# A change to a kernel

A Trainium2 kernel in Tile. Each change is traced through the code before it is run; then its result is given, and at the end why.

## The inputs

From the reference program:

~~~python
D_MODEL = 2048
BATCH = 1
SEQ = 256
DEPTH = 2
N_MIXERS = 3
HEAD_DIM = 64
ROPE_DIM = HEAD_DIM // 4
ROPE_THETA = 500000.0
NORM_EPS = 1e-5
A_HEADS = D_MODEL // HEAD_DIM
A_KV_HEADS = A_HEADS // 8
A_GROUP = A_HEADS // A_KV_HEADS
A_WIDTH = A_HEADS * HEAD_DIM
A_KV_WIDTH = A_KV_HEADS * HEAD_DIM
A_IN = 2 * A_WIDTH + 2 * A_KV_WIDTH
A_WINDOW = 128
A_QBLOCK = 128
B_HEADS = D_MODEL // HEAD_DIM
B_KV_GROUPS = 4
B_GROUP = B_HEADS // B_KV_GROUPS
B_WIDTH = B_HEADS * HEAD_DIM
B_KV_WIDTH = B_KV_GROUPS * HEAD_DIM
B_N_BRANCH = 3
B_IN = 2 * B_WIDTH + 6 * B_KV_WIDTH + B_N_BRANCH * B_HEADS
CMP_BLOCK = 32
CMP_STRIDE = 16
CMP_HIDDEN = 4 * HEAD_DIM
SLC_BLOCK = 64
SLC_TOPK = 16
B_WINDOW = 512
B_QBLOCK = 64
WIN_QBLOCK = 128
C_WIDTH = D_MODEL
C_IN = 4 * C_WIDTH
CONV_WIDTH = 3
N_A = (DEPTH + 2) // N_MIXERS
N_B = (DEPTH + 1) // N_MIXERS
N_C = DEPTH // N_MIXERS
kernel_name = "hybrid_swa_nsa_shortconv_trunk"
~~~

The reference program's inputs, by name, type and shape:

~~~text
x: float32 [1, 256, 2048]
positions: int32 [1, 256]
norm_w: float32 [2, 2048]
final_norm_w: float32 [2048]
a_w_in: float32 [1, 2048, 4608]
a_sinks: float32 [1, 32]
a_w_out: float32 [1, 2048, 2048]
b_w_in: float32 [1, 2048, 5728]
b_cmp_k_pos: float32 [1, 32, 64]
b_cmp_k_w1: float32 [1, 2048, 256]
b_cmp_k_w2: float32 [1, 256, 64]
b_cmp_v_pos: float32 [1, 32, 64]
b_cmp_v_w1: float32 [1, 2048, 256]
b_cmp_v_w2: float32 [1, 256, 64]
b_w_out: float32 [1, 2048, 2048]
c_w_in: float32 [0, 2048, 8192]
c_conv_w: float32 [0, 3, 2048]
c_w_out: float32 [0, 2048, 2048]
~~~

## The kernel

This version passes the check below.

~~~python
import heapq
import math
from collections import deque
from contextlib import ExitStack
import numpy as np
import concourse.bass as bass
import concourse.tile as tile
from concourse import mybir
from concourse._compat import with_exitstack
F32 = mybir.dt.float32
F32R = mybir.dt.float32r
I32 = mybir.dt.int32
AF = mybir.ActivationFunctionType
OP = mybir.AluOpType
AX = mybir.AxisListType
P = 128
D = 2048
KT = D // P
NT = 2
S = NT * P
NG = 4
HPG = 8
HD = 64
NB = 512
EPS = 1e-5
NEG = -3.0e38
FIRST, LAST = 1 << 20, -(1 << 20)
FLOOR = -1.0e38
NC_CMP = 15
CH = 256
KEYS_B = 2 * S + 16
INV_FREQ = [1.0, 0.1939227432012558, 0.03760603070259094, 0.007292664609849453,
            0.0014142135623842478, 0.00027424818836152554, 5.3182957344688475e-05,
            1.0313385246263351e-05]
MAGIC = 12582912.0
TWO_PI = (6.28125, 0.0019350051879882812, 3.019916050561733e-07)
def _sliced_shape(shape, idx):
    idx = idx if isinstance(idx, tuple) else (idx,)
    out, box, d = [], [], 0
    for i in idx:
        if i is None:
            out.append(1)
            continue
        n = shape[d]
        d += 1
        if isinstance(i, slice):
            r = range(*i.indices(n))
            out.append(len(r))
            box.append((r[0], r[-1] + 1))
        else:
            box.append((i, i + 1))
    return tuple(out) + tuple(shape[d:]), tuple(box)
def _rearranged_shape(shape, pattern, kw):
    def parse(side):
        groups, cur = [], None
        for tok in side.replace("(", " ( ").replace(")", " ) ").split():
            if tok == "(":
                cur = []
            elif tok == ")":
                groups.append(cur)
                cur = None
            elif cur is None:
                groups.append([tok])
            else:
                cur.append(tok)
        return groups
    lhs, rhs = (parse(s) for s in pattern.split("->"))
    size = dict(kw)
    for group, n in zip(lhs, shape):
        free = [a for a in group if a not in size]
        known = math.prod(size[a] for a in group if a in size)
        for a in free:
            size[a] = n // known
    return tuple(math.prod(size[a] for a in g) for g in rhs)
class View:
    def __init__(self, base, steps, shape, dtype, box):
        self.base, self.steps, self.shape, self.dtype, self.box = base, steps, tuple(shape), dtype, box
    def _with(self, step, shape=None, dtype=None, box=None):
        return View(self.base, self.steps + (step,), shape or self.shape, dtype or self.dtype, box or self.box)
    def __getitem__(self, idx):
        shape, box = _sliced_shape(self.shape, idx)
        return self._with(lambda a: a[idx], shape, box=None if self.steps else box)
    def rearrange(self, pattern, **kw):
        return self._with(lambda a: a.rearrange(pattern, **kw), _rearranged_shape(self.shape, pattern, kw))
    def bitcast(self, dt):
        return self._with(lambda a: a.bitcast(dt), dtype=dt)
    def to_broadcast(self, shape):
        return self._with(lambda a: a.to_broadcast(shape), shape)
    def strides(self, ap):
        return self._with(lambda a: bass.AP(tensor=a.tensor, offset=a.offset, ap=[a.ap[0]] + ap),
                          (self.shape[0],) + tuple(n for _, n in ap))
    def resolve(self):
        a = self.base.real()
        for step in self.steps:
            a = step(a)
        return a
class Tile(View):
    def __init__(self, plan, pool, shape, dtype, tag, name, bufs, psum):
        super().__init__(self, (), shape, dtype, None)
        self.pool, self.tag, self.name, self.bufs, self.psum = pool, tag, name, bufs, psum
        self.accesses, self.tile, self.left, self.made = [], None, 0, False
        ring = plan.rings.setdefault((id(pool), tag), [])
        self.before = ring[-1] if ring else None
        self.old = ring[-bufs] if len(ring) >= bufs else None
        ring.append(self)
    def real(self):
        if not self.made:
            if self.before is not None:
                self.before.real()
            self.made = True
            self.tile = self.pool.tile(list(self.shape), self.dtype, tag=self.tag, name=self.name, bufs=self.bufs)
        return self.tile
class Ring:
    def __init__(self, plan, pool, psum=False):
        self.plan, self.pool, self.psum = plan, pool, psum
    def tile(self, shape, dtype, name, tag=None, bufs=1):
        return Tile(self.plan, self.pool, shape, dtype, tag or name, name, bufs, self.psum)
class Engine:
    def __init__(self, plan, name, real):
        self.plan, self.name, self.real = plan, name, real
    def __getattr__(self, method):
        return lambda *args, **kw: self.plan.record(self, method, args, kw)
class Op:
    pass
def _overlap(a, b):
    return a is None or b is None or all(x[0] < y[1] and y[0] < x[1] for x, y in zip(a, b))
def _price(eng, method, args, kw, out, ins):
    n = math.prod(out.shape[1:]) if out is not None else 0
    if eng == "PE":
        lhs = args[1] if len(args) > 1 else kw["lhsT"]
        r = lhs.dtype == F32R
        if method == "transpose":
            return (out.shape[-1] * (1 if r else 2) / 2.4 + 2, 0)
        if r:
            return (max(n, 256) / 2.4 + 2, 0)
        return (n * (4 if out.shape[0] > 64 else 2) / 2.4 + 2, 0)
    if method == "dma_start":
        return (1050 if eng == "POOL" else 60, 2200)
    ptrs = sum(isinstance(kw.get(k), View) for k in ("scale", "bias", "scalar", "scalar1"))
    ptrs += sum(isinstance(a, View) and math.prod(a.shape[1:]) == 1 and n > 2 for a in args[1:])
    psum = any(v.base.psum for v in ins)
    if eng == "ACT":
        return (0.833 * n + (51 if psum else 93) + 93 * ptrs + (93 if "accum_out" in kw else 0), 0)
    if eng == "DVE":
        fast = method in ("tensor_copy", "tensor_scalar") and not psum
        m = max(n, *(math.prod(v.shape[1:]) for v in ins)) if ins else n / 2
        return ((0.52 if fast else 1.042) * m + 69 + 61 * ptrs + 10, 0)
    return (1.667 * n + 185 + (300 if kw.get("op") == OP.pow else 0), 0)
class Plan:
    LATENCY = {"PE": 220, "ACT": 150, "DVE": 150, "POOL": 150, "SP": 0}
    SLACK = {"PE": 400, "ACT": 0, "DVE": 0, "POOL": 0, "SP": 0}
    BYTES_NS = 350.0
    def __init__(self):
        self.rings, self.ops, self.early = {}, [], 0
    def record(self, eng, method, args, kw):
        operands = list(enumerate(args)) + list(kw.items())
        outs = [a for n, a in operands if isinstance(a, View) and n in (0, "out", "accum_out")]
        ins = [a for n, a in operands if isinstance(a, View) and n not in (0, "out", "accum_out")]
        op = Op()
        op.i, op.eng, op.early = len(self.ops), eng.name, self.early
        op.deps, op.order = set(), set()
        def emit():
            def real(a):
                return a.resolve() if isinstance(a, View) else a
            return getattr(eng.real, method)(*[real(a) for a in args], **{k: real(a) for k, a in kw.items()})
        op.emit = emit
        for vs, writes in ((ins, False), (outs, True)):
            for v in vs:
                b = v.base
                if not b.accesses:
                    if b.old is not None:
                        op.deps.update(a[0] for a in b.old.accesses)
                    if b.before is not None and b.before.accesses:
                        op.order.add(b.before.accesses[0][0])
                else:
                    op.order.add(b.accesses[0][0])
                for j, box, wrote, who in b.accesses:
                    if ((writes or wrote) and _overlap(v.box, box)) or (b.psum and who != eng.name):
                        op.deps.add(j)
        for vs, writes in ((ins, False), (outs, True)):
            for v in vs:
                v.base.accesses.append((op.i, v.box, writes, eng.name))
        op.bases = {id(v.base): v.base for v in ins + outs}.values()
        for b in op.bases:
            b.left += 1
        op.deps.discard(op.i)
        op.order.discard(op.i)
        big = [v for v in outs if v is not kw.get("accum_out")]
        op.cost, op.tail = _price(eng.name, method, args, kw, big[0] if big else None, ins)
        op.bytes = 0
        if method == "dma_start":
            v = (outs + ins)[0]
            op.bytes = 4 * math.prod(v.shape)
        self.ops.append(op)
        return op
    def order(self):
        ops = self.ops
        users = [[] for _ in ops]
        left = [0] * len(ops)
        ready = [0.0] * len(ops)
        for op in ops:
            left[op.i] = len(op.deps) + len(op.order)
            for d in op.deps:
                users[d].append((op.i, True))
            for d in op.order:
                users[d].append((op.i, False))
        free = dict.fromkeys(self.LATENCY, 0.0)
        waiting = {e: [] for e in free}
        able = {e: [] for e in free}
        events, dma_free = [0.0], 0.0
        for op in ops:
            if not left[op.i]:
                heapq.heappush(waiting[op.eng], (0.0, op.i))
        started = []
        while events:
            t = heapq.heappop(events)
            moved = True
            while moved:
                moved = False
                for e in free:
                    if free[e] > t:
                        continue
                    while waiting[e] and waiting[e][0][0] <= t:
                        i = heapq.heappop(waiting[e])[1]
                        heapq.heappush(able[e], (i - ops[i].early, i))
                    if not able[e]:
                        if waiting[e]:
                            heapq.heappush(events, waiting[e][0][0])
                        continue
                    i = heapq.heappop(able[e])[1]
                    op = ops[i]
                    op.start = t
                    end = t + op.cost
                    free[e] = end
                    if op.bytes:
                        dma_free = max(dma_free, end + 700) + op.bytes / self.BYTES_NS
                        end = dma_free + 1500
                    heapq.heappush(events, free[e])
                    started.append((t, i))
                    moved = True
                    for u, data in users[i]:
                        o = ops[u]
                        at = t
                        if data:
                            at = end + (0 if o.eng == op.eng and not op.bytes
                                        else self.LATENCY[op.eng] + self.SLACK[o.eng])
                        ready[u] = max(ready[u], at)
                        left[u] -= 1
                        if not left[u]:
                            heapq.heappush(waiting[o.eng], (ready[u], u))
                            heapq.heappush(events, max(t, ready[u]))
        assert len(started) == len(ops)
        self.length = max(op.start + op.cost for op in ops)
        return [ops[i] for _, i in started]
    def emit(self):
        for op in self.order():
            op.emit()
            for b in op.bases:
                b.left -= 1
                if not b.left:
                    b.tile = None
@with_exitstack
def trunk(ctx: ExitStack, tc: tile.TileContext, x, positions, norm_w, final_norm_w,
          a_w_in, a_sinks, a_w_out, b_w_in, kc_pos, kc_w1, kc_w2, vc_pos, vc_w1, vc_w2,
          b_w_out, consts, out):
    nc = tc.nc
    plan = Plan()
    PE, ACT, DVE, POOL, SP = (Engine(plan, n, e) for n, e in (
        ("PE", nc.tensor), ("ACT", nc.scalar), ("DVE", nc.vector), ("POOL", nc.gpsimd), ("SP", nc.sync)))
    sb = Ring(plan, ctx.enter_context(tc.tile_pool(name="sb", bufs=1)))
    pp = Ring(plan, ctx.enter_context(tc.tile_pool(name="pp", bufs=1, space=bass.MemoryType.PSUM)), psum=True)
    ctx.enter_context(tc.manual_schedule())
    def acc_bank(name):
        return pp.tile([P, NB], F32, tag="acc", name=name, bufs=3)
    def s_bank(name):
        return pp.tile([P, NB], F32, tag="s", name=name, bufs=2)
    def t_bank(name, dt=F32):
        return pp.tile([P, 4, P], dt, tag="t", name=name, bufs=2)
    def dram(ap, off, pattern):
        return bass.AP(tensor=ap.tensor, offset=ap.offset + off, ap=pattern)
    def copy(out, in_, scale=1.0):
        ACT.activation(out, in_, AF.Copy, scale=scale)
    pos_i = sb.tile([P, NT], I32, name="pos_i")
    POOL.dma_start(pos_i, dram(positions, 0, [[1, P], [P, NT]]))
    cst = sb.tile([P, P + 8], F32, name="cst")
    SP.dma_start(cst, dram(consts, 0, [[CW, P], [1, P + 8]]))
    ident = cst[:, 0:P]
    xt = [sb.tile([P, D], F32, name=f"x{t}") for t in range(NT)]
    for h in range(2):
        for t in range(NT):
            SP.dma_start(xt[t][:, h * 1024:(h + 1) * 1024],
                         dram(x, t * P * D + h * 1024, [[D, P], [1, 1024]]))
        if h == 0:
            nw = sb.tile([32, 512], F32, tag="q32", name="nw", bufs=2)[:, 0:P]
            SP.dma_start(nw, dram(norm_w, 0, [[P, 32], [1, P]]))
    sinks = sb.tile([P, 32], F32, name="sinks")
    POOL.dma_start(sinks, dram(a_sinks, 0, [[0, P], [1, 32]]))
    identr = sb.tile([P, P], F32R, name="identr")
    DVE.tensor_copy(identr, ident)
    nhalf = sb.tile([P, 1], F32, name="nhalf")
    DVE.memset(nhalf, -0.5)
    posf = sb.tile([P, NT], F32, name="posf")
    DVE.tensor_copy(posf, pos_i)
    ang = sb.tile([P, NT, 8], F32, name="ang")
    for t in range(NT):
        DVE.tensor_scalar(ang[:, t], cst[:, P:P + 8], posf[:, t:t + 1], None, op0=OP.mult)
    red = sb.tile([P, 2, NT, 8], F32, name="red")
    rnd = sb.tile([P, 2, NT, 8], F32, name="rnd")
    for i, shift in enumerate((0.0, 0.25)):
        DVE.tensor_scalar(rnd[:, i], ang, 1.0 / (2.0 * math.pi), shift, op0=OP.mult, op1=OP.add)
        DVE.tensor_scalar(rnd[:, i], rnd[:, i], MAGIC, None, op0=OP.add)
        DVE.tensor_scalar(rnd[:, i], rnd[:, i], -MAGIC, None, op0=OP.add)
        src = ang
        for c in TWO_PI:
            DVE.scalar_tensor_tensor(red[:, i], rnd[:, i], -c, src, op0=OP.mult, op1=OP.add)
            src = red[:, i]
        if i:
            DVE.tensor_scalar(red[:, i], red[:, i], math.pi / 2, None, op0=OP.add)
    lim = float(np.nextafter(np.float32(math.pi), np.float32(0)))
    DVE.tensor_scalar(red, red, lim, -lim, op0=OP.min, op1=OP.max)
    cs = sb.tile([P, NT, 2, 8], F32, name="cs")
    sn = sb.tile([P, NT, 2, 8], F32, name="sn")
    ACT.activation(sn[:, :, 1, :], red[:, 0], AF.Sin)
    ACT.activation(cs[:, :, 0, :], red[:, 1], AF.Sin)
    DVE.tensor_copy(cs[:, :, 1, :], cs[:, :, 0, :])
    DVE.tensor_scalar(sn[:, :, 0, :], sn[:, :, 1, :], -1.0, None, op0=OP.mult)
    mask = sb.tile([P, 4, P], F32, name="mask")
    mask_c = sb.tile([P, NT, 16], F32, name="mask_c")
    for m in (mask, mask_c):
        POOL.memset(m, 0.0)
    for m in (mask[:, 0], mask[:, 2]):
        POOL.affine_select(out=m, in_=m, pattern=[[-1, P]], compare_op=OP.is_ge, fill=NEG,
                           base=0, channel_multiplier=1)
    POOL.affine_select(out=mask[:, 3], in_=mask[:, 3], pattern=[[1, P]], compare_op=OP.is_ge,
                       fill=NEG, base=-1, channel_multiplier=-1)
    for t in range(NT):
        POOL.affine_select(out=mask_c[:, t], in_=mask_c[:, t], pattern=[[-16, 16]],
                           compare_op=OP.is_ge, fill=NEG, base=P * t - 31, channel_multiplier=1)
    mflat = mask.rearrange("p a b -> p (a b)")
    nsink = sb.tile([P, 32], F32, name="nsink")
    DVE.tensor_scalar(nsink, sinks, -1.0, None, op0=OP.mult)
    gT = sb.tile([P, 32], F32, name="gT")
    tb = t_bank("nwT")
    PE.transpose(tb[:, 0, 0:32], nw, ident[0:32, 0:32])
    copy(gT, tb[:, 0, 0:32])
    urgent, queue = deque(), deque()
    state = {"credit": 0.0, "rate": 0.0}
    flags = set()
    def run_one():
        if urgent:
            try:
                return next(urgent[0])
            except StopIteration:
                urgent.popleft()
                return 0.0
        if queue:
            try:
                return next(queue[0])
            except StopIteration:
                queue.popleft()
                return 0.0
        return None
    def background():
        state["credit"] = min(state["credit"] + state["rate"], 2 * state["rate"] + 200)
        while state["credit"] > 0:
            c = run_one()
            if c is None:
                state["credit"] = min(state["credit"], 0.0)
                return
            state["credit"] -= c
    def need(flag):
        while flag not in flags:
            c = run_one()
            assert c is not None, flag
    def new_hT():
        return (sb.tile([P, KT, S], F32R, tag="hT_hi", name="hT_hi"),
                sb.tile([P, KT, S], F32R, tag="hT_lo", name="hT_lo"))
    ssq = [sb.tile([P, NT, 4], F32, name=f"ssq{i}") for i in range(3)]
    rms = [sb.tile([P, NT], F32, name=f"r{i}") for i in range(3)]
    rq = [sb.tile([P, NT], F32, name=f"rq{i}") for i in range(2)]
    rh = [sb.tile([P, NT], F32, name=f"rh{i}") for i in range(2)]
    rbc = sb.tile([P, S], F32, name="rbc")
    def square(i, t, j):
        junk = sb.tile([P, NB], F32, tag="q32", name="junk", bufs=2)
        ACT.activation(junk, xt[t][:, j * NB:(j + 1) * NB], AF.Square, accum_out=ssq[i][:, t, j:j + 1])
    def rstd(i):
        ms = sb.tile([P, NT], F32, tag="ms", name="ms", bufs=2)
        DVE.tensor_reduce(ms, ssq[i], AX.X, OP.add)
        DVE.tensor_scalar(ms, ms, 1.0 / D, EPS, op0=OP.mult, op1=OP.add)
        POOL.tensor_tensor(out=rms[i], in0=ms, in1=nhalf.to_broadcast([P, NT]), op=OP.pow)
    def scales(i):
        rstd(i)
        DVE.tensor_scalar(rq[i], rms[i], HD ** -0.5, None, op0=OP.mult)
        DVE.tensor_scalar(rh[i], rms[i], 0.5, None, op0=OP.mult)
    def scale_rows(i):
        tb = t_bank("rbc")
        for t in range(NT):
            PE.transpose(tb[:, t, :], rh[i][:, t:t + 1].to_broadcast([P, P]), ident)
        copy(rbc, tb[:, 0:2, :].rearrange("p a b -> p (a b)"))
    def hT_col(i, hT, t, j):
        tb = t_bank("xT")
        for k in range(4):
            kt = 4 * j + k
            PE.transpose(tb[:, k, :], xt[t][:, kt * P:(kt + 1) * P], ident)
        for k in range(4):
            kt = 4 * j + k
            g = gT[:, i * KT + kt:i * KT + kt + 1]
            hi = hT[0][:, kt, t * P:(t + 1) * P]
            copy(hi, tb[:, k, :], scale=g)
            DVE.scalar_tensor_tensor(hT[1][:, kt, t * P:(t + 1) * P], tb[:, k, :], g, hi.bitcast(F32),
                                     op0=OP.mult, op1=OP.subtract)
    steps = []
    class Step:
        pass
    def load(st):
        raw = sb.tile([P, 1024], F32, tag="raw", name="raw", bufs=4)
        st.raw = raw
        st.dma(raw)
    def split(st):
        n = st.cols
        plan.early = FIRST
        st.hi = sb.tile([P, 1024], F32R, tag="w_hi", name="w_hi", bufs=3)
        st.lo = sb.tile([P, 1024], F32R, tag="w_lo", name="w_lo", bufs=3)
        copy(st.hi[:, 0:n], st.raw[:, 0:n])
        DVE.tensor_sub(st.lo[:, 0:n], st.raw[:, 0:n], st.hi[:, 0:n])
        plan.early = 0
    def w_dma(w, row0, nk, col0, ncol, width):
        def dma(raw):
            SP.dma_start(raw[:, 0:nk * ncol].rearrange("p (k n) -> p k n", k=nk),
                         dram(w, row0 * width + col0, [[width, P], [P * width, nk], [1, ncol]]))
        return dma
    def add_steps(w, width, col0, kind, act, post, before=None):
        blk = {}
        def mk(i):
            st = Step()
            st.cols = 1024
            st.dma = w_dma(w, i * 2 * P, 2, col0, NB, width)
            def half(b):
                if before:
                    before(i)
                hT = act()
                if i == 0:
                    blk[b] = acc_bank(f"acc{b}")
                ps = blk[b]
                for kk in range(2):
                    kt = 2 * i + kk
                    wh, wl = (w_[:, kk * NB:(kk + 1) * NB] for w_ in (st.hi, st.lo))
                    for pi, (ai, w_) in enumerate(((0, wh), (0, wl), (1, wh))):
                        first = kt == 0 and pi == 0
                        last = kt == KT - 1 and pi == 2
                        if kind == "tok":
                            plan.early = LAST
                            PE.matmul(ps, hT[ai][:, kt, b * P:(b + 1) * P], w_, start=first, stop=last)
                            plan.early = 0
                        else:
                            plan.early = LAST
                            for f in range(2):
                                fc = (2 * b + f) * P
                                PE.matmul(ps[:, f * S:(f + 1) * S], w_[:, fc:fc + P], hT[ai][:, kt, :],
                                          start=first and f == 0, stop=last, skip_group_check=True)
                            plan.early = 0
                if i == KT // 2 - 1:
                    post(b, ps)
            st.halves = [lambda: half(0), lambda: half(1)]
            return st
        for i in range(KT // 2):
            steps.append(mk(i))
    def rope(v, t, nh):
        tmp = sb.tile([P, 2, HPG, 16], F32, tag="rope", name="rope")
        a, b = tmp[:, 0, 0:nh, :], tmp[:, 1, 0:nh, :]
        def bc(tab, lo, n):
            return tab[:, t].rearrange("p a b -> p (a b)")[:, None, lo:lo + n].to_broadcast([P, nh, n])
        POOL.tensor_tensor(out=a, in0=v[:, :, 0:16], in1=bc(cs, 0, 16), op=OP.mult)
        POOL.tensor_tensor(out=b[:, :, 0:8], in0=v[:, :, 8:16], in1=bc(sn, 0, 8), op=OP.mult)
        POOL.tensor_tensor(out=b[:, :, 8:16], in0=v[:, :, 0:8], in1=bc(sn, 8, 8), op=OP.mult)
        POOL.tensor_tensor(out=v[:, :, 0:16], in0=a, in1=b, op=OP.add)
    qs = {}
    def post_q(layer, g):
        def post(t, ps):
            q32 = sb.tile([P, HPG, HD], F32, tag="q32", name="q32", bufs=2)
            copy(q32.rearrange("p h d -> p (h d)"), ps, scale=rq[layer][:, t:t + 1])
            rope(q32, t, HPG)
            s = sb.tile([P, HPG, 2, HD], F32R, tag="qs", name="qs", bufs=2)
            copy(s[:, :, 0, :], q32)
            DVE.tensor_sub(s[:, :, 1, :], q32, s[:, :, 0, :])
            qs[layer, g, t] = s
            flags.add(("q", layer, g, t))
        return post
    def q_transposed(layer, g, t):
        s = qs.pop((layer, g, t))
        qT = sb.tile([P, HPG, P], F32R, tag="qT", name="qT", bufs=2)
        for h in range(2):
            tb = t_bank("qT", F32R)
            for i in range(4):
                PE.transpose(tb[:, i, :], s[:, 4 * h + i].rearrange("p a d -> p (a d)"), identr)
            copy(qT[:, 4 * h:4 * h + 4, :], tb.bitcast(F32))
            yield 230.0
        return qT
    def key_stack(k32, n, name):
        s = sb.tile([P, 2, NG, 2, HD], F32R, tag="qs", name=name, bufs=2)
        src = k32[0:n, :, None, :].to_broadcast([n, NG, 2, HD])
        copy(s[0:n, 0], src)
        DVE.tensor_sub(s[0:n, 1], src, s[0:n, 0])
        return s
    def keys_to(kT, s, off):
        for hl in range(2):
            tb = t_bank("kT", F32R)
            for g in range(NG):
                PE.transpose(tb[:, g, :], s[:, hl, g].rearrange("p a d -> p (a d)"), identr)
            copy(kT[:, :, hl, off:off + P], tb.bitcast(F32))
            yield 230.0
    def post_kv(layer, kT, offs, vt):
        def post(t, ps):
            k32 = sb.tile([P, HPG, HD], F32, tag="q32", name="k32", bufs=2)[:, 0:NG]
            copy(k32.rearrange("p h d -> p (h d)"), ps[:, 0:256], scale=rms[layer][:, t:t + 1])
            DVE.tensor_scalar(vt()[:, t, :], ps[:, 256:512], rms[layer][:, t:t + 1], None, op0=OP.mult)
            rope(k32, t, NG)
            s = key_stack(k32, P, "kstack")
            urgent.append(keys_to(kT(), s, offs[t]))
        return post
    us = {}
    def post_z(layer, g):
        def post(b, ps):
            if b == 0:
                us[layer, g] = sb.tile([P, 4, S], F32, tag="u", name="u", bufs=2)
            u = us[layer, g][:, 2 * b:2 * b + 2, :]
            DVE.tensor_tensor(u, ps.rearrange("p (a b) -> p a b", a=2),
                              rbc[:, None, :].to_broadcast([P, 2, S]), op=OP.mult)
            th = sb.tile([P, 2, S], F32, tag="q32", name="th", bufs=2)
            ACT.activation(th, u, AF.Tanh)
            DVE.scalar_tensor_tensor(u, th, 1.0, u, op0=OP.add, op1=OP.mult)
            if b == 1:
                flags.add(("z", layer, g))
        return post
    def new_aT():
        return (sb.tile([P, KT, S], F32R, tag="aT_hi", name="aT_hi"),
                sb.tile([P, KT, S], F32R, tag="aT_lo", name="aT_lo"))
    def finalize(layer, g, t, pv, aT):
        while ("z", layer, g) not in flags:
            yield None
        u = us[layer, g][:, :, t * P:(t + 1) * P]
        DVE.tensor_tensor(u, u, pv, op=OP.mult)
        hi = aT[0][:, 4 * g:4 * g + 4, t * P:(t + 1) * P]
        copy(hi, u)
        DVE.tensor_sub(aT[1][:, 4 * g:4 * g + 4, t * P:(t + 1) * P], u, hi)
        flags.add(("a", layer, g, t))
        yield 0.0
    def evac(i, out, in_):
        if i % 2:
            DVE.tensor_copy(out, in_)
        else:
            copy(out, in_)
    def pt_tile():
        return sb.tile([P, 4, P], F32, tag="pt", name="pt", bufs=4)
    def pv_pair(pv, v, pts, first, last):
        for par in range(2):
            PE.matmul(pv[par * HD:(par + 1) * HD], v, pts[par], start=first, stop=last)
    def a_scores(g, t, kT, qT, par, sm, nm, den):
        n = (t + 1) * P
        mk = mflat[:, 2 * P:2 * P + n]
        k0 = P - t * P
        per = NB // n
        for i0 in range(0, 4, per):
            ps = s_bank("s")
            for i in range(i0, i0 + per):
                o = ps[:, (i - i0) * n:(i - i0 + 1) * n]
                for hl in range(2):
                    PE.matmul(o, qT[:, 2 * i + par, :], kT[:, g, hl, k0:k0 + n], start=hl == 0, stop=hl == 1)
            for i in range(i0, i0 + per):
                h = g * HPG + 2 * i + par
                DVE.tensor_tensor_reduce(out=sm[0][:, i, 0:n], in0=ps[:, (i - i0) * n:(i - i0 + 1) * n], in1=mk,
                                         scale=-1.0, scalar=nsink[:, h:h + 1], op0=OP.add, op1=OP.min,
                                         accum_out=nm[:, i:i + 1])
                ACT.activation(sm[0][:, i, 0:n], sm[0][:, i, 0:n], AF.Exp, scale=-1.0,
                               bias=nm[:, i:i + 1], accum_out=den[:, i:i + 1])
            yield 220.0 * per
        es = sb.tile([P, 4], F32, tag="es", name="es", bufs=2)
        h0 = g * HPG + par
        DVE.tensor_tensor(es, nm, sinks[:, h0:h0 + 7:2], op=OP.add)
        ACT.activation(es, es, AF.Exp)
        DVE.tensor_tensor(den, den, es, op=OP.add)
        DVE.reciprocal(den, den)
        POOL.tensor_tensor(out=sm[0][:, :, 0:n], in0=sm[0][:, :, 0:n],
                           in1=den[:, :, None].to_broadcast([P, 4, n]), op=OP.mult)
        yield 0.0
    def p_transposed(sms, br, off, k):
        pts = []
        for par in range(2):
            tb = t_bank("pT")
            for i in range(4):
                PE.transpose(tb[:, i, :], sms[par][br][:, i, off:off + P], ident)
            pt = pt_tile()
            evac(par + k, pt, tb)
            pts.append(pt)
            yield 440.0
        return pts
    def sm_tile():
        return sb.tile([P, 4, S], F32, tag="sm", name="sm", bufs=4)
    def pv_blocks(sms, blocks, pv, close):
        prev = None
        for k, (br, off, v) in enumerate(blocks):
            pts = yield from p_transposed(sms, br, off, k)
            if prev:
                pv_pair(pv, *prev, prev_first, False)
                yield 900.0
            prev, prev_first = (v, pts), k == 0
        pv_pair(pv, *prev, prev_first, close)
        yield 900.0
    def zip_pieces(a, b):
        live = [x_ for x_ in (a, b) if x_ is not None]
        while live:
            for x_ in list(live):
                try:
                    yield next(x_)
                except StopIteration:
                    live.remove(x_)
    def pv_bank():
        return pp.tile([P, 4, P], F32, tag="pv", name="pv", bufs=1)
    def a_front(g, t, kT, box):
        while ("q", 0, g, t) not in flags:
            yield None
        qT = yield from q_transposed(0, g, t)
        sms = []
        for par in range(2):
            sm = [sm_tile()]
            nm = sb.tile([P, 4], F32, tag="nm", name="nm", bufs=4)
            den = sb.tile([P, 4], F32, tag="den", name="den", bufs=4)
            yield from a_scores(g, t, kT, qT, par, sm, nm, den)
            sms.append(sm)
        box.append(sms)
    def a_back(g, t, vt, sms, aT):
        pv = pv_bank()
        gs = slice(g * HD, (g + 1) * HD)
        yield from pv_blocks(sms, [(0, i * P, vt[:, t - i, gs]) for i in range(t + 1)], pv, True)
        yield from finalize(0, g, t, pv, aT)
    def pipeline(units, front, back):
        prev = None
        for u in units + [None]:
            box = []
            fr = front(*u, box) if u else None
            bk = back(*prev[0], prev[1]) if prev else None
            yield from zip_pieces(fr, bk)
            prev = (u, box[0]) if u else None
    A_IN = a_w_in.shape[2]
    hT0 = new_hT()
    kTA = sb.tile([P, NG, 2, KEYS_B], F32R, tag="kT", name="kTA")
    vA = sb.tile([P, NT, NG * HD], F32, tag="va", name="vA")
    aTA = new_aT()
    def first_block(i):
        if i not in first_done:
            first_done.add(i)
            j = i // 2 + 1
            if j < 4:
                hT_col(0, hT0, i % 2, j)
            for t, jj in {0: [(0, 0), (0, 1)], 1: [(1, 0), (1, 1)], 2: [(0, 2), (0, 3)], 3: [(1, 2), (1, 3)]}.get(i, []):
                square(0, t, jj)
            if i == 4:
                scales(0)
            if i == 5:
                scale_rows(0)
    first_done = set()
    add_steps(a_w_in[0], A_IN, 2048, "tok", lambda: hT0,
              post_kv(0, lambda: kTA, (P, 0), lambda: vA), before=first_block)
    for g in range(NG):
        add_steps(a_w_in[0], A_IN, g * NB, "tok", lambda: hT0, post_q(0, g))
        add_steps(a_w_in[0], A_IN, 2560 + g * NB, "feat", lambda: hT0, post_z(0, g))
    nA = len(steps)
    hT1 = []
    def out_before(layer):
        def before(i):
            for t in range(NT):
                need(("a", layer, i // 2, t))
        return before
    def hT_gen(j):
        for t in range(NT):
            hT_col(1, hT1[0], t, j)
            yield 440.0
        flags.add(("hT", j))
        if j == 3:
            scales(1)
            yield 0.0
            scale_rows(1)
            yield 220.0
    def post_out_a(j):
        def post(t, ps):
            cols = slice(j * NB, (j + 1) * NB)
            DVE.tensor_tensor(xt[t][:, cols], ps, xt[t][:, cols], op=OP.add)
            square(1, t, j)
            if t == NT - 1:
                if not hT1:
                    hT1.append(new_hT())
                urgent.append(hT_gen(j))
        return post
    for j in range(4):
        add_steps(a_w_out[0], D, j * NB, "tok", lambda: aTA, post_out_a(j),
                  before=out_before(0) if j == 0 else None)
    nA_out = len(steps)
    B_IN = b_w_in.shape[2]
    hT_b = lambda: hT1[0]
    lay = {}
    def b_tiles():
        lay["kT"] = sb.tile([P, NG, 2, KEYS_B], F32R, tag="kT", name="kTB")
        lay["vs"] = sb.tile([P, NT, NG * HD], F32, tag="va", name="vs")
        lay["vw"] = sb.tile([P, NT, NG * HD], F32, tag="vw", name="vw")
        lay["kc"] = [room(NG * P).rearrange("p (g u) -> p g u", g=NG) for _ in range(2)]
        lay["vbd"] = sb.tile([P, NG, P], F32R, tag="vbd", name="vbd")
        lay["gate"] = sb.tile([P, NT, 3, 32], F32, tag="gate", name="gate")
        DVE.memset(lay["kT"][:, :, :, 271:272].bitcast(F32), 0.0)
        DVE.memset(lay["vbd"].bitcast(F32), 0.0)
    def kc_gen(t, s):
        for kind in range(2):
            tb = t_bank("kcT")
            for g in range(NG):
                PE.transpose(tb[:, g, :], s[:, kind * NG + g].rearrange("p a d -> p (a d)"), ident)
            for par in range(2):
                rows = slice(par * HD, (par + 1) * HD)
                evac(par, lay["kc"][kind][rows, :, t * HD:(t + 1) * HD], tb[rows, :, par::2])
            yield 440.0
        if t == NT - 1:
            for kind in range(2):
                yield from mlp_inputs(kind)
    def post_kc(t, ps):
        if t == 0:
            b_tiles()
        s = sb.tile([P, 2 * NG, 2, HD], F32, tag="qs", name="kcdup", bufs=2)
        DVE.tensor_scalar(s, ps.rearrange("p (a d) -> p a d", d=HD)[:, :, None, :].to_broadcast([P, 2 * NG, 2, HD]),
                          rms[1][:, t:t + 1], None, op0=OP.mult)
        urgent.append(kc_gen(t, s))
    mlp = {}
    POS = {0: kc_pos, 1: vc_pos}
    W1 = {0: kc_w1, 1: vc_w1}
    W2 = {0: kc_w2, 1: vc_w2}
    def room(n, rows=P):
        o = mlp["used"]
        mlp["used"] += n
        return mlp["room"][0:rows, o:o + n]
    def mlp_loads():
        mlp["X"] = sb.tile([P, KT * S], F32R, tag="aT_hi", name="X")
        mlp["room"] = sb.tile([P, KT * S], F32, tag="aT_lo", name="room")
        mlp["used"] = 0
        for kind in range(2):
            mlp["pos", kind] = room(P, KT)
            POOL.dma_start(mlp["pos", kind], dram(POS[kind], 0, [[P, KT], [1, P]]))
            mlp["w2", kind] = room(2 * HD).rearrange("p (a d) -> p a d", a=2)
            POOL.dma_start(mlp["w2", kind], dram(W2[kind], 0, [[HD, P], [P * HD, 2], [1, HD]]))
        mlp["fold"] = room(60, 122)
        POOL.dma_start(mlp["fold"], dram(consts, P + 8, [[CW, 122], [1, 60]]))
        mlp["sel"] = room(NG * HD, 60).rearrange("p (a d) -> p a d", a=NG)
        POOL.dma_start(mlp["sel"], dram(consts, P + 68, [[CW, 60], [HD, NG], [1, HD]]))
    def mlp_inputs(kind):
        tb = t_bank("posT")
        PE.transpose(tb[:, 0, 0:KT], mlp["pos", kind], ident[0:KT, 0:KT])
        X = mlp["X"][:, kind * 2048:kind * 2048 + KT * 122].rearrange("p (k m) -> p k m", k=KT)
        posT = tb[:, 0, 0:KT]
        copy(X[:, :, 60], posT)
        DVE.tensor_sub(X[:, :, 121], posT, X[:, :, 60])
        kcT = lay["kc"][kind]
        for g in range(NG):
            src = kcT[:, g, :].strides([[1, KT], [8, NC_CMP]])
            hi = X[:, :, g * NC_CMP:(g + 1) * NC_CMP]
            copy(hi, src)
            DVE.tensor_sub(X[:, :, 61 + g * NC_CMP:61 + (g + 1) * NC_CMP], src, hi)
            if g % 2:
                yield 60.0
        mlp["X", kind] = X
        flags.add(("X", kind))
        yield 0.0
    def mlp_tail(kind, ps):
        H = room(CH)
        copy(H[0:122], ps[0:122, 0:CH])
        yield 0.0
        tb = t_bank("hid")
        for ut in range(2):
            PE.matmul(tb[:, ut, 0:60], H[0:122, ut * P:(ut + 1) * P], mlp["fold"], start=True, stop=True)
        xg, x3 = (room(120).rearrange("p (a b) -> p a b", a=2) for _ in range(2))
        copy(xg, tb[:, 0:2, 0:60])
        DVE.tensor_tensor(x3, xg, xg, op=OP.mult)
        DVE.tensor_scalar(x3, x3, 0.044715, 1.0, op0=OP.mult, op1=OP.add)
        DVE.tensor_tensor(x3, x3, xg, op=OP.mult)
        ACT.activation(x3, x3, AF.Tanh, scale=math.sqrt(2.0 / math.pi))
        DVE.tensor_scalar(xg, xg, 0.5, None, op0=OP.mult)
        DVE.scalar_tensor_tensor(xg, x3, 1.0, xg, op0=OP.add, op1=OP.mult)
        yield 220.0
        yield 0.0
        tb = t_bank("cmp")
        for ut in range(2):
            PE.matmul(tb[0:60, 0, 0:HD], xg[:, ut, :], mlp["w2", kind][:, ut, :], start=ut == 0, stop=ut == 1)
        c32 = room(HD, 60)
        copy(c32, tb[0:60, 0, 0:HD])
        yield 220.0
        if kind == 0:
            s = sb.tile([P, 1024], F32R, tag="qs", name="cstack", bufs=2)[0:60, 0:256].rearrange(
                "p (a b d) -> p a b d", a=2, b=2)
            src = c32[:, None, :].to_broadcast([60, 2, HD])
            copy(s[:, 0], src)
            DVE.tensor_sub(s[:, 1], src, s[:, 0])
            yield 0.0
            tb = t_bank("ckT", F32R)
            for hl in range(2):
                PE.transpose(tb[:, hl, 0:60], s[:, hl].rearrange("p a d -> p (a d)"), identr[0:60, 0:60])
            for hl in range(2):
                copy(lay["kT"][:, :, hl, 256:271],
                     tb[:, hl, 0:60].bitcast(F32).rearrange("p (g c) -> p g c", g=NG))
            yield 110.0
            flags.add("kcmp")
        else:
            yield 0.0
            tb = t_bank("vsel")
            for g in range(NG):
                for b in range(2):
                    PE.matmul(tb[b * HD:(b + 1) * HD, g, 0:HD], mlp["sel"][:, g, :], c32, start=True, stop=True)
            vh = sb.tile([P, 1024], F32R, tag="qs", name="vh", bufs=2)[:, 0:256].rearrange("p (g d) -> p g d", g=NG)
            copy(vh, tb[:, :, 0:HD])
            for b in range(2):
                for hl in range(2):
                    rows = slice(b * HD + hl * 32, b * HD + hl * 32 + 32)
                    o = lay["vbd"][rows, :, b * HD:(b + 1) * HD]
                    if hl == 0:
                        copy(o, vh[rows].bitcast(F32))
                    else:
                        DVE.tensor_sub(o, tb[rows, :, 0:HD], vh[rows])
            yield 900.0
            flags.add("vcmp")
    def add_mlp(kind):
        box = {}
        def mk(i):
            st = Step()
            st.cols = 1024
            st.dma = w_dma(W1[kind][0], i * 4 * P, 4, 0, CH, CH)
            def half(b):
                if i == 0 and b == 0:
                    need(("X", kind))
                    box["ps"] = acc_bank("mlp")
                X = mlp["X", kind]
                ps = box["ps"]
                for kk in (2 * b, 2 * b + 1):
                    kt = 4 * i + kk
                    for pi, w_ in enumerate((st.hi, st.lo)):
                        PE.matmul(ps[0:122, 0:CH], X[:, kt, :], w_[:, kk * CH:(kk + 1) * CH],
                                  start=kt == 0 and pi == 0, stop=kt == KT - 1 and pi == 1)
                if i == 3 and b == 1:
                    urgent.append(mlp_tail(kind, ps))
            st.halves = [lambda: half(0), lambda: half(1)]
            return st
        for i in range(4):
            steps.append(mk(i))
    def gate_gen(g32):
        tb = t_bank("gate")
        for t in range(NT):
            PE.transpose(tb[:, t, 0:96], g32[:, t * P:(t + 1) * P], ident[0:96, 0:96])
        for t in range(NT):
            o = lay["gate"][:, t].rearrange("p a b -> p (a b)")
            ACT.activation(o, tb[:, t, 0:96], AF.Tanh, scale=rh[1][:, t:t + 1])
        DVE.tensor_scalar(lay["gate"], lay["gate"], 0.5, 0.5, op0=OP.mult, op1=OP.add)
        flags.add("gate")
        yield 220.0
    def add_gates():
        box = {}
        def mk(i):
            st = Step()
            st.cols = 8 * 96
            st.dma = w_dma(b_w_in[0], i * 8 * P, 8, 3584, 96, B_IN)
            def half(b):
                if i == 0 and b == 0:
                    box["ps"] = acc_bank("gates")
                ps, hT = box["ps"], hT_b()
                for kk in range(4 * b, 4 * b + 4):
                    kt = 8 * i + kk
                    wh, wl = (w_[:, kk * 96:(kk + 1) * 96] for w_ in (st.hi, st.lo))
                    for pi, (ai, w_) in enumerate(((0, wh), (0, wl), (1, wh))):
                        PE.matmul(ps[0:96, 0:S], w_, hT[ai][:, kt, :], start=kt == 0 and pi == 0,
                                  stop=kt == KT - 1 and pi == 2)
                if i == 1 and b == 1:
                    g32 = room(S, 96)
                    copy(g32, ps[0:96, 0:S])
                    urgent.append(gate_gen(g32))
            st.halves = [lambda: half(0), lambda: half(1)]
            return st
        for i in range(2):
            steps.append(mk(i))
    def b_before(i):
        if i % 2 == 0:
            need(("hT", i // 2))
    def b_add(col, kind, post, before=None):
        add_steps(b_w_in[0], B_IN, col, kind, hT_b, post, before=before)
    aTB = []
    b_add(2048, "tok", post_kc, before=b_before)
    b_add(2560, "tok", post_kv(1, lambda: lay["kT"], (128, 0), lambda: lay["vs"]))
    add_mlp(0)
    b_add(3072, "tok", post_kv(1, lambda: lay["kT"], (272, 400), lambda: lay["vw"]))
    add_mlp(1)
    add_gates()
    for g in range(NG):
        b_add(g * NB, "tok", post_q(1, g))
        b_add(3680 + g * NB, "feat", post_z(1, g))
    nB = len(steps)
    def b_scores(g, t, qT, par, sm, nm, den, sc):
        kT = lay["kT"]
        for i in range(4):
            h = 2 * i + par
            if t == 0:
                spans = [(128, 272)]
            else:
                spans = [(0, 272), (272, 256)]
            banks = []
            for off, n in spans:
                ps = s_bank("s")
                banks.append(ps)
                for hl in range(2):
                    PE.matmul(ps[:, 0:n], qT[:, h, :], kT[:, g, hl, off:off + n], start=hl == 0, stop=hl == 1)
            if t == 0:
                parts = [(banks[0][:, 0:P], mflat[:, 0:P]), (banks[0][:, 144:272], mflat[:, 0:P])]
                pc = banks[0][:, P:P + 16]
            else:
                parts = [(banks[0][:, 0:S], mflat[:, 0:S]), (banks[1][:, 0:S], mflat[:, P:P + S])]
                pc = banks[0][:, S:S + 16]
            n = (t + 1) * P
            for br, (src, mk) in enumerate(parts):
                DVE.tensor_tensor_reduce(out=sm[br][:, i, 0:n], in0=src, in1=mk, scale=-1.0, scalar=-NEG,
                                         op0=OP.add, op1=OP.min, accum_out=nm[:, br, i:i + 1])
                if br == 0:
                    DVE.tensor_tensor(sc[:, h, :], pc, mask_c[:, t, :], op=OP.add)
                ACT.activation(sm[br][:, i, 0:n], sm[br][:, i, 0:n], AF.Exp, scale=-1.0,
                               bias=nm[:, br, i:i + 1], accum_out=den[:, br, i:i + 1])
            yield 230.0 * len(spans)
        DVE.reciprocal(den, den)
        h0 = g * HPG + par
        DVE.tensor_tensor(den, den, lay["gate"][:, t, 1:3, h0:h0 + 7:2], op=OP.mult)
        n = (t + 1) * P
        for br in range(2):
            eng = POOL if br else DVE
            eng.tensor_tensor(out=sm[br][:, :, 0:n], in0=sm[br][:, :, 0:n],
                              in1=den[:, br, :, None].to_broadcast([P, 4, n]), op=OP.mult)
        yield 0.0
    def cmp_softmax(g, t, sc):
        mx = sb.tile([P, HPG], F32, tag="mx", name="mx")
        DVE.tensor_reduce(mx, sc, AX.X, OP.max)
        DVE.tensor_scalar(mx, mx, FLOOR, None, op0=OP.max)
        DVE.tensor_tensor(sc, sc, mx[:, :, None].to_broadcast([P, HPG, 16]), op=OP.subtract)
        ACT.activation(sc, sc, AF.Exp)
        DVE.tensor_reduce(mx, sc, AX.X, OP.add)
        DVE.tensor_scalar(mx, mx, 1e-30, None, op0=OP.max)
        DVE.reciprocal(mx, mx)
        DVE.tensor_tensor(mx, mx, lay["gate"][:, t, 0, g * HPG:(g + 1) * HPG], op=OP.mult)
        POOL.tensor_tensor(out=sc, in0=sc, in1=mx[:, :, None].to_broadcast([P, HPG, 16]), op=OP.mult)
        pc = sb.tile([P, HPG, 2, 2, 16], F32R, tag="pc", name="pc")
        src = sc[:, :, None, :].to_broadcast([P, HPG, 2, 16])
        copy(pc[:, :, :, 0, :], src)
        DVE.tensor_sub(pc[:, :, :, 1, :], src, pc[:, :, :, 0, :])
        return pc
    def b_front(g, t, box):
        while ("q", 1, g, t) not in flags or "kcmp" not in flags or "gate" not in flags:
            yield None
        qT = yield from q_transposed(1, g, t)
        sms = []
        sc = sb.tile([P, HPG, 16], F32, tag="sc", name="sc", bufs=2)
        for par in range(2):
            sm = [sm_tile() for _ in range(2)]
            nm = sb.tile([P, 2, 4], F32, tag="nmb", name="nmb", bufs=4)
            den = sb.tile([P, 2, 4], F32, tag="denb", name="denb", bufs=4)
            yield from b_scores(g, t, qT, par, sm, nm, den, sc)
            sms.append(sm)
        pc = cmp_softmax(g, t, sc)
        yield 0.0
        box.append((sms, pc))
    def b_back(g, t, ctx_):
        sms, pc = ctx_
        if not aTB:
            aTB.append(new_aT())
        while "vcmp" not in flags:
            yield None
        gs = slice(g * HD, (g + 1) * HD)
        vs, vw = lay["vs"], lay["vw"]
        if t == 0:
            blocks = [(0, 0, vs[:, 0, gs]), (1, 0, vw[:, 0, gs])]
        else:
            blocks = [(0, 0, vs[:, 1, gs]), (0, P, vs[:, 0, gs]), (1, 0, vw[:, 0, gs]), (1, P, vw[:, 1, gs])]
        pv = pv_bank()
        yield from pv_blocks(sms, blocks, pv, False)
        tb = t_bank("pcT", F32R)
        for i in range(4):
            PE.transpose(tb[:, i, :], pc[:, 2 * i:2 * i + 2].rearrange("p a b c d -> p (a b c d)"), identr)
        pcT = sb.tile([P, 4, P], F32R, tag="pt", name="pcT", bufs=4)
        copy(pcT, tb.bitcast(F32))
        yield 230.0
        yield 0.0
        PE.matmul(pv.rearrange("p a b -> p (a b)"), lay["vbd"][:, g, :], pcT.rearrange("p a b -> p (a b)"),
                  start=False, stop=True)
        yield 220.0
        yield from finalize(1, g, t, pv, aTB[0])
    gf = {}
    def post_out_b(j):
        def post(t, ps):
            cols = slice(j * NB, (j + 1) * NB)
            if not gf:
                gf["t"] = sb.tile([P, KT * S], F32, tag="hT_hi", name="gf")[:, 0:D]
                POOL.dma_start(gf["t"], dram(final_norm_w, 0, [[0, P], [1, D]]))
            DVE.tensor_tensor(xt[t][:, cols], ps, xt[t][:, cols], op=OP.add)
            square(2, t, j)
            POOL.tensor_tensor(out=xt[t][:, cols], in0=xt[t][:, cols], in1=gf["t"][:, cols], op=OP.mult)
        return post
    for j in range(4):
        add_steps(b_w_out[0], D, j * NB, "tok", lambda: aTB[0], post_out_b(j),
                  before=out_before(1) if j == 0 else None)
    units = [(g, t) for g in range(NG) for t in range(NT)]
    queue.append(pipeline(units, lambda g, t, box: a_front(g, t, kTA, box),
                          lambda g, t, sms: a_back(g, t, vA, sms, aTA)))
    n = len(steps)
    AHEAD, LOADS = 2, 4
    for i, st in enumerate(steps):
        st.idx = i
    for i in range(min(LOADS, n)):
        load(steps[i])
    for t in range(NT):
        hT_col(0, hT0, t, 0)
    for i in range(AHEAD):
        split(steps[i])
    rates = [(0, 450.0), (nA, 900.0), (nA + 8, 600.0), (nA_out, 700.0), (nB, 1200.0)]
    for i, st in enumerate(steps):
        for start, r in rates:
            if i == start:
                state["rate"] = r
        if i == nA_out:
            mlp_loads()
        if i == nA + 8:
            queue.append(pipeline(units, b_front, b_back))
        if i + LOADS < n:
            load(steps[i + LOADS])
        if i + AHEAD < n:
            split(steps[i + AHEAD])
        for h in st.halves:
            h()
            background()
    rstd(2)
    for h in range(2):
        for t in range(NT):
            v = xt[t][:, h * 1024:(h + 1) * 1024]
            if t == 0:
                DVE.tensor_scalar(v, v, rms[2][:, t:t + 1], None, op0=OP.mult)
            else:
                copy(v, v, scale=rms[2][:, t:t + 1])
            SP.dma_start(dram(out, t * P * D + h * 1024, [[D, P], [1, 1024]]), v)
    plan.emit()
CW = P + 8 + 60 + NG * HD
def _consts():
    c = np.zeros((P, CW), np.float32)
    c[:, 0:P] = np.eye(P, dtype=np.float32)
    c[:, P:P + 8] = np.asarray(INV_FREQ, np.float32)
    fold = c[:, P + 8:P + 68]
    for m in range(60):
        fold[m, m] = 1.0
        fold[61 + m, m] = 1.0
    fold[60, :] = 1.0
    fold[121, :] = 1.0
    sel = c[:, P + 68:].reshape(P, NG, 4, 16)
    for g in range(NG):
        for j in range(NC_CMP):
            sel[g * NC_CMP + j, g, :, j] = 1.0
    return c
_INS = ["x", "positions", "norm_w", "final_norm_w", "a_w_in", "a_sinks", "a_w_out", "b_w_in",
        "b_cmp_k_pos", "b_cmp_k_w1", "b_cmp_k_w2", "b_cmp_v_pos", "b_cmp_v_w1", "b_cmp_v_w2", "b_w_out"]
def kernel(**inputs):
    import concourse.bacc as _bacc
    from concourse.bass_utils import run_bass_kernel_spmd as _run
    nc = _bacc.Bacc("TRN2", target_bir_lowering=False, num_devices=1)
    arrays, args = {}, []
    data = {name: np.ascontiguousarray(inputs[name]) for name in _INS}
    data["consts"] = _consts()
    for name, a in data.items():
        arrays[f"in_{name}"] = a
        args.append(nc.dram_tensor(f"in_{name}", a.shape, mybir.dt.from_np(a.dtype), kind="ExternalInput").ap())
    args.append(nc.dram_tensor("out_0", (1, S, D), F32, kind="ExternalOutput").ap())
    with tile.TileContext(nc) as tc:
        trunk(tc, *args)
    r = _run(nc, [arrays], core_ids=[0])
    return r.results[0]["out_0"]
~~~

## The check

Each version is built for the chip and then run in the instruction-level simulator with its race detector on. The run must end, and the outputs must be finite and agree with the reference within bounds. A version can fail by a data race, a semaphore race, a deadlock, NaN or inf, wrong values, a read of memory that it has not written, or a refusal by the build. The simulator fills memory that was never written with NaN and refuses most reads of bytes that still belong to an earlier tile. Tile gives a tile its slot at its first write; tiles of one tag take their slots in the order in which the code first writes them, while other ready work may be reordered; a deadlock over slots is found when the kernel is built. The race detector takes semaphore waits and drains, with what follows from them, as order. Queue order serves between TensorE's matmuls and transposes, except in the row-tile case below; on another engine it does not order a compute instruction's write after an earlier compute instruction's read, whatever the distance. It also counts as data races, when nothing orders them, two engines on one PSUM bank and 32-partition quadrant, reads included; two matmuls from different row tiles of one tiling mode into one bank and quadrant; and two Pool instructions in which different Q7 cores both read or both write the same 16 partitions, the cores being counted from each operand's start partition. A wait on an engine's compute instruction covers its earlier compute instructions. Most reads of SBUF or PSUM bytes last written under another tensor's name are refused, padding included.

## Change 1, to the kernel above

~~~diff
--- before.py
+++ after.py
@@ -148,7 +148,7 @@
     return (1.667 * n + 185 + (300 if kw.get("op") == OP.pow else 0), 0)
 class Plan:
     LATENCY = {"PE": 220, "ACT": 150, "DVE": 150, "POOL": 150, "SP": 0}
-    SLACK = {"PE": 400, "ACT": 0, "DVE": 0, "POOL": 0, "SP": 0}
+    SLACK = {"PE": 0, "ACT": 0, "DVE": 0, "POOL": 0, "SP": 0}
     BYTES_NS = 350.0
     def __init__(self):
         self.rings, self.ops, self.early = {}, [], 0
@@ -168,8 +168,6 @@
             for v in vs:
                 b = v.base
                 if not b.accesses:
-                    if b.old is not None:
-                        op.deps.update(a[0] for a in b.old.accesses)
                     if b.before is not None and b.before.accesses:
                         op.order.add(b.before.accesses[0][0])
                 else:
@@ -195,6 +193,10 @@
         return op
     def order(self):
         ops = self.ops
+        for ring in self.rings.values():
+            for b in ring:
+                if b.old is not None and b.accesses:
+                    ops[b.accesses[0][0]].deps.update(a[0] for a in b.old.accesses)
         users = [[] for _ in ops]
         left = [0] * len(ops)
         ready = [0.0] * len(ops)
~~~

### Trace

1. The diff, hunk by hunk.
- Hunk 1: `SLACK["PE"]` goes from 400 to 0. It is used only in `at = end + (... LATENCY[op.eng] + SLACK[o.eng])` in `order()`, so it changes the emission order.
- Hunk 2: `record` no longer adds `b.old.accesses` to the deps of a tile's first access.
- Hunk 3: `order()` adds the same edges after all recording. It touches every tag with reuse: `acc`, `s`, `t`, `pv`, `raw`, `w_hi`, `q32`, `qs`, `sm`, `pt`, `aT_hi`, `aT_lo`, `hT_hi`, `kT`, `va`, `u` and others. No instruction, shape or operand changes.

2. Effect of hunk 3. The new edge set is a superset of the old one: it also covers accesses to `old` recorded after the new tile's first access. Where none exist, the edges are identical. Where one exists, an earlier-recorded op now depends on a later-recorded one, and a cycle trips `assert len(started) == len(ops)`. The question is whether any tile is accessed after its slot successor is first written.

3. Weight rings. Step i does `load(i+4)` with `raw` bufs=4. The old tile is raw i, last read in `split(i)` at iteration i-2. `split(i+2)` with bufs=3 reuses w(i-1), last read in the halves of iteration i-1. For i=0, 50 and the last step, every access to the old tile comes earlier.

4. `acc`, bufs=3. A block opens blk[0] and blk[1] at i==0 and reads them in `post` at i==7. The next block's blk[0] reuses the previous block's predecessor, and its blk[1] reuses the previous blk[0]; both are already read. The mlp bank is read late, in the generator `mlp_tail` (`copy(H[0:122], ps...)`). The sequence is mlp, A, B, then mlp(1), which takes mlp(0)'s slot 8 steps later. For kind 1 the sequence is mlp1, gates, q0 blk0, and q0 blk1 reuses it 2.5 steps later. `background()` serves `urgent` first at rate 700, so the copy is recorded within one or two half-steps.

5. `t`, bufs=2. In `q_transposed`, `keys_to`, `p_transposed`, `kc_gen`, `gate_gen` and `b_back`, the write and evacuation happen before the yield. In `mlp_inputs`, `posT` is read before the first yield. Each `tb` in `mlp_tail` is consumed before its yield. `s` banks are likewise read within one piece. No late access arises here.

6. `qs`, bufs=2. `post_q` writes `s` and the front reads it later. The `s` of (g+1,0) reuses (g,0) 16 steps later, so front(g,0) must have run `q_transposed` by then.
- Credit per group in layer A is 32×450 = 14400. Two units cost about 2×(460+~1300 front, ~1800–3800 back), roughly 9000.
- In layer B the credit is 32×700 = 22400. Front costs 460+1840 and 460+3680; back costs about 4000 and 7570. The total is about 18000.
- A yielded `None` ends `background()`, and `finalize` waits on z(g), which is set only 8 steps before post_q(g+1).
- The zip order is front(g,0), then front(g,1) with back(g,0), so both `q_transposed` of group g come before or alongside that stall.
- A late read would also have broken the passing version. Its plan would emit the new write without waiting, and `b.tile` release in Tile follows the access set.

The last point does not close the step; the ordering of the zip does. Front(g,1) starts its transposes at the first pieces of the second round, well before post_q(g+1).

7. `aT_hi`/`aT_lo`. `mlp_loads` at i == nA_out makes `X` and `room` successors of aTA, and every A out-projection matmul is already recorded by then. aTB is first written in `finalize(1,0,0)`, after "kcmp", "gate", "vcmp" and z(0), so all `X` and `room` accesses precede it.
- hT1's first write (`hT_gen(0)`) follows nA, where hT0's reads end.
- kTB and `vs` are written after `need(("a",0,3,t))`.
- `gf` follows nB.

8. `u`, bufs=2. u(g+2) reuses u(g), and `finalize(g,1)` runs in the round with front(g+1,0), well before post_z(g+2). The first u of layer B follows `out_before(0)`. `sm`, bufs=4: layer A uses 2 per unit, so the old tile is two units back. Layer B uses 4 per unit, so front(u+1) writes the `sm` of unit u while `zip_pieces` interleaves back(u), which still reads them. This is a real late access.

9. Following that case. The first TTR of front(u+1) into sm tile 0 now depends on all of back(u)'s `p_transposed` reads of it. A cycle exists if those reads depend on the TTR.
- Among their deps are the `t` slot's old accesses and the `order` edge on the previous `t` tile's first access. Those tiles are pT banks, the two qT banks of the front, or banks from an earlier round such as pcT; the qT banks and the earlier ones precede the TTR.
- `evac` into `pt` depends on pv matmuls of back(u).
- `urgent` `t` users do not depend on scores.
- The front's later score matmuls wait on `s` slots, which back(u) never uses.
- `pc` (bufs=1) is rewritten in `cmp_softmax(u+1)` after about 12 pieces, while back(u) reads it after 8 pieces (t=0) or 14 (t=1). The pcT transposes depend on nothing in the front, so there is no cycle.

10. The new edges put the emitted order on the side of slot release, so they remove waits that could deadlock under `tc.manual_schedule()`. The SLACK change reorders only within deps. Data deps and the PSUM cross-engine deps `(b.psum and who != eng.name)` remain, and Tile places the semaphores.

11. Weighing. The riskiest edge is the `sm` reuse in `b_front` against `b_back`. It is acyclic because `p_transposed` touches only the `t` and `pt` rings. The residual risk is an untraced plan cycle tripping the assert. A pass is expected.

Verdict before the run: it passes the check (chance of passing: 85 in 100).

### Result

The version passed the check.

## Why change 1 passed

A near version deadlocked:

~~~text
DeadlockException: Deadlock detected!
Tile raw_5702 (needed by I-5703, InstDMACopy from kernel.py::165) is waiting for a slot of tag 'raw' (without tag= or offset=, a tile's tag is its name) of pool 'sb' (bufs=4); all of that tag's slots are held by raw_5429, raw_5475, raw_5564, raw_5617.
Tile sm_5667 (needed by I-5668, InstCustomDveAnt from kernel.py::165) is waiting for a slot of tag 'sm' (without tag= or offset=, a tile's tag is its name) of pool 'sb' (bufs=4); all of that tag's slots are held by sm_5493, sm_5542, sm_5575, sm_5656.
[cut]
~~~

From that version to this one:

~~~diff
--- before.py
+++ after.py
@@ -169,6 +169,4 @@
                 b = v.base
                 if not b.accesses:
-                    if b.old is not None:
-                        op.deps.update(a[0] for a in b.old.accesses)
                     if b.before is not None and b.before.accesses:
                         op.order.add(b.before.accesses[0][0])
@@ -196,4 +194,8 @@
     def order(self):
         ops = self.ops
+        for ring in self.rings.values():
+            for b in ring:
+                if b.old is not None and b.accesses:
+                    ops[b.accesses[0][0]].deps.update(a[0] for a in b.old.accesses)
         users = [[] for _ in ops]
         left = [0] * len(ops)
~~~

The rule comes from the code and the message: a tile's first write needs a free slot, so the plan should emit it after every access of the tile `bufs` back.

The tight place is `sm` (bufs=4) in layer B. `b_front` takes four tiles per unit, while `zip_pieces` interleaves it with `b_back` of the previous unit, which reads that unit's four in `p_transposed`; some of those reads are recorded after the new first writes.

In the near version `record` ran `op.deps.update(a[0] for a in b.old.accesses)` at the first access, so it missed reads recorded later. The new write could be emitted ahead of them. The message shows this state: sm_5667 (I-5668) waits, and all four slots are held.

The message names no cycle. Likely the VectorE write blocks the `evac` copies behind it, which free the `t` banks the remaining transposes need. `tc.manual_schedule()` keeps VectorE's instructions in the emitted order, so those copies cannot go ahead of the waiting write. The wait of raw_5702 likely follows, since `split` reads `raw` on VectorE.

The loop in `order()` adds these edges from the full access lists. No cycle forms, because those transposes never depend on the new scores.

The earlier passing kernel had the same gap; likely only the order produced by `SLACK["PE"]` = 400 hid it. Nothing was run on the chip.

The trace in hindsight. Steps 8 to 10 decided it: the late `sm` reads, and edges without a cycle.

False steps:
- Step 6, "~1300 front" and "roughly 9000": scores cost 1760 per unit, and two units total 9780, still under 14400.
- Step 6, "A late read would also have broken the passing version": that version has late `sm` reads and passes.
- Step 9, "after 8 pieces (t=0) or 14 (t=1)": `pc` is read after 6 and 12.
- Step 9, "depend on nothing in the front": the `t` ring orders them after the front's qT banks, which precede the scores.
- Step 11, "`p_transposed` touches only the `t` and `pt` rings": it also reads the previous unit's `sm` tiles; the edge is acyclic because the writes of those tiles precede the new scores.

Step 6's `qs` timing rested on estimated credits. The pass settles step 11's doubt: no plan cycle tripped the assert.

To carry over. When a kernel fixes its own emission order and interleaves generators, check for each reused tag whether the old tile is still read after its successor's first write is recorded. The reuse edge must cover those later reads without closing a cycle, or a change of timing constants alone can deadlock on slots.
